# A change to a kernel

A Trainium2 kernel in Tile for eight cores. Each change is traced through the code before it is run; then its result is given, and at the end why.

## The inputs

From the reference program:

~~~python
D_MODEL = 1024
BATCH = 1
SEQ = 1024
DEPTH = 1
SSM_D_INNER = D_MODEL
SSM_HEAD_DIM = 64
SSM_HEADS = SSM_D_INNER // SSM_HEAD_DIM
SSM_GROUPS = 4
SSM_STATE = 128
SSM_CONV = 4
SSM_CHUNK = 128
SSM_CONV_DIM = SSM_D_INNER + 2 * SSM_GROUPS * SSM_STATE
ATT_D = D_MODEL
ATT_HEAD_DIM = 64
ATT_HEADS = ATT_D // ATT_HEAD_DIM
ATT_BLOCK = 128
RMS_EPS = 1e-6
IN_SPLITS = (SSM_D_INNER, SSM_CONV_DIM, SSM_HEADS, ATT_D, ATT_D, ATT_D, ATT_HEADS, ATT_D, D_MODEL, D_MODEL)
IN_COLS = SSM_D_INNER + SSM_CONV_DIM + SSM_HEADS + 4 * ATT_D + ATT_HEADS + 2 * D_MODEL
kernel_name = 'hybrid_ssd_fox_gated_merge'
_drawn_inputs = setup_float32
def setup_float32(seed: int = 0) -> dict:
    key = jax.random.key(0)
    ks = jax.random.split(key, 16)
    f32 = jnp.float32
    nl = DEPTH
    nrm = jax.random.normal
    x = nrm(ks[0], (BATCH, SEQ, D_MODEL), f32)
    pre_norm_g = 1.0 + 0.05 * nrm(ks[1], (nl, D_MODEL), f32)
    w_in = nrm(ks[2], (nl, D_MODEL, IN_COLS), f32) * D_MODEL ** -0.5
    conv_w = nrm(ks[3], (nl, SSM_CONV, SSM_CONV_DIM), f32) * SSM_CONV ** -0.5
    conv_b = 0.02 * nrm(ks[4], (nl, SSM_CONV_DIM), f32)
    dt0 = jnp.exp(jax.random.uniform(ks[5], (nl, SSM_HEADS), f32, minval=math.log(1e-3), maxval=math.log(1e-1)))
    dt_bias = dt0 + jnp.log(-jnp.expm1(-dt0))
    a_log = jnp.log(jax.random.uniform(ks[6], (nl, SSM_HEADS), f32, minval=1.0, maxval=16.0))
    d_skip = 1.0 + 0.1 * nrm(ks[7], (nl, SSM_HEADS), f32)
    ssm_norm_g = 1.0 + 0.05 * nrm(ks[8], (nl, SSM_D_INNER), f32)
    fgate_b = jax.random.uniform(ks[9], (nl, ATT_HEADS), f32, minval=1.0, maxval=4.0)
    w_branch_ssm = nrm(ks[10], (nl, SSM_D_INNER, D_MODEL), f32) * SSM_D_INNER ** -0.5
    w_branch_att = nrm(ks[11], (nl, ATT_D, D_MODEL), f32) * ATT_D ** -0.5
    w_out = nrm(ks[12], (nl, D_MODEL, D_MODEL), f32) * D_MODEL ** -0.5
    post_norm_g = 1.0 + 0.05 * nrm(ks[13], (nl, D_MODEL), f32)
    return {'x': x, 'pre_norm_g': pre_norm_g, 'w_in': w_in, 'conv_w': conv_w, 'conv_b': conv_b,
            'dt_bias': dt_bias, 'a_log': a_log, 'd_skip': d_skip, 'ssm_norm_g': ssm_norm_g,
            'fgate_b': fgate_b, 'w_branch_ssm': w_branch_ssm, 'w_branch_att': w_branch_att,
            'w_out': w_out, 'post_norm_g': post_norm_g}
def setup_float32(seed=0):
    import zlib
    import numpy as np
    out = dict(_drawn_inputs(seed))
    spreads = {}
    factors = {'conv_b': 2.977}
    for name, (base, spread) in spreads.items():
        noise = np.random.default_rng([zlib.crc32(name.encode()), seed]).standard_normal(out[name].shape)
        drawn = base * np.exp(spread * noise) if base else spread * noise
        out[name] = __import__('jax').numpy.asarray(drawn.astype(out[name].dtype))
    for name, factor in factors.items():
        out[name] = (out[name] * factor).astype(out[name].dtype)
    return out
def setup_inputs():
    return {k: jnp.asarray(v).astype(jnp.bfloat16) for k, v in setup_float32(0).items()}
~~~

## The kernel

This version passes the check below.

~~~python
from contextlib import ExitStack
import concourse.bass as bass
import concourse.tile as tile
from concourse import mybir
from concourse.libnrt import PhysicalAddress
from concourse.replica_groups import get_dma_mask_from_physical, logical_to_physical_core_id
F32 = mybir.dt.float32
BF = mybir.dt.bfloat16
ACT = mybir.ActivationFunctionType
ALU = mybir.AluOpType
AX = mybir.AxisListType
T = 1024
KT = 8
EPS = 1e-6
O_Z, O_XS, O_B, O_C, O_DT = 0, 1024, 2048, 2560, 3072
O_Q, O_K, O_V, O_F, O_ZA, O_GS, O_GA = 3088, 4112, 5136, 6160, 6176, 7200, 8224
def input_shard_spec():
    c8 = ("core_a", "core_b", "hbm")
    return {
        "dt_bias": (None, c8),
        "a_log": (None, c8),
        "d_skip": (None, c8),
        "fgate_b": (None, c8),
    }
class Ordered:
    def __init__(self, tc, engine):
        self._tc, self._engine = tc, engine
    def __getattr__(self, name):
        call = getattr(self._engine, name)
        def issue(*args, **kwargs):
            return self._tc.keep_in_program_order(call(*args, **kwargs))
        return issue
def kernel(tc: tile.TileContext, ins: dict, outs: list) -> None:
    nc = tc.nc
    pe, dve, act, pool, sp = (Ordered(tc, e) for e in (nc.tensor, nc.vector, nc.scalar, nc.gpsimd, nc.sync))
    win, out, x2 = ins["w_in"][0], outs[0], ins["x"][0]
    pid = nc.partition_id()
    grp = pid // 2
    bc = (pid % 2) * 512 + grp * 128
    groups = [list(range(8))]
    with (
        tc.sbuf_pool(name="sb", bufs=1) as sb,
        tc.psum_pool(name="ps", bufs=1) as ps,
        ExitStack() as exchanges,
    ):
        _n = [0]
        def S(shape, dt=BF, tag=None, bufs=1):
            _n[0] += 1
            return sb.tile(shape, dt, name=f"t{_n[0]}", tag=tag or f"t{_n[0]}", bufs=bufs)
        def P(tag, shape, dt):
            _n[0] += 1
            return ps.tile(list(shape), dt, name=f"p{_n[0]}", tag=tag, bufs=2)
        def P1(shape=(128, 512), dt=F32):
            return P("b1", shape, dt)
        def PM(shape=(128, 512), dt=F32):
            return P("mm", shape, dt)
        def P2(shape=(128, 1024), dt=F32):
            return P("b2", shape, dt)
        def load_cols(off, n, idx, width=None, tag=None):
            t = S([128, KT, width or n], tag=tag)
            sp.dma_start(out=t[:, :, 0:n], in_=win[:, bass.ds(idx * n + off, n)].rearrange("(k p) c -> p k c", p=128))
            return t
        xb = [S([128, 1024], BF, tag=f"pk{b}", bufs=2) for b in range(8)]
        rows_g = S([8, 128])
        rows = S([18, 128])
        act.dma_start(out=rows_g[:], in_=ins["pre_norm_g"][0].rearrange("(k p) -> k p", p=128))
        def load_x(bs):
            for b in bs:
                sp.dma_start(out=xb[b][:], in_=x2[b * 128:(b + 1) * 128, :])
        load_x(range(4))
        wv = S([128, KT, 132])
        hp = S([128, 6])
        for i, off in enumerate((O_DT, O_F)):
            sp.dma_start(out=wv[:, :, 128 + 2 * i:130 + 2 * i], in_=win[:, bass.ds(pid * 2 + off, 2)].rearrange("(k p) c -> p k c", p=128))
        sp.dma_start(out=wv[:, :, 0:128], in_=win[:, bass.ds(pid * 128 + O_V, 128)].rearrange("(k p) c -> p k c", p=128))
        load_x(range(4, 8))
        w_q = load_cols(O_Q, 128, pid, tag="w_q")
        w_k = load_cols(O_K, 128, pid, tag="w_k")
        for i, nm_ in enumerate(("dt_bias", "fgate_b", "a_log")):
            sp.dma_start(out=hp[:, 2 * i:2 * i + 2], in_=ins[nm_][0:1, :].to_broadcast([128, 2]))
        sp.dma_start(out=rows[0:8, :], in_=ins["ssm_norm_g"][0].rearrange("(k p) -> k p", p=128))
        for i, cols in enumerate((bass.ds(pid * 128, 128), bass.ds(bc + 1024, 128))):
            sp.dma_start(out=rows[8 + 4 * i:12 + 4 * i, :], in_=ins["conv_w"][0][:, cols])
            sp.dma_start(out=rows[16 + i:17 + i, :], in_=ins["conv_b"][0:1, cols])
        dsk16 = S([128, 1])
        for h in range(2):
            sp.dma_start(out=dsk16[h * 64:(h + 1) * 64, :], in_=ins["d_skip"][0:1, h:h + 1].to_broadcast([64, 1]))
        w_bc = S([128, KT, 128], tag="w_B")
        sp.dma_start(out=w_bc[:], in_=win[:, bass.ds(bc + O_B, 128)].rearrange("(k p) c -> p k c", p=128))
        w_xs = load_cols(O_XS, 128, pid, tag="w_xs")
        w_z = load_cols(O_Z, 128, pid, tag="w_z")
        w_za = load_cols(O_ZA, 128, pid, tag="w_za")
        w_g = S([128, KT, 2048], tag="w_g")
        for k in range(0, KT, 2):
            sp.dma_start(out=w_g[:, k:k + 2, :], in_=win[k * 128:(k + 2) * 128, O_GS:O_GS + 2048].rearrange("(k p) c -> p k c", p=128))
        w_bs = S([128, KT, 1024], tag="w_bs")
        w_ba = S([128, KT, 1024])
        for t, nm_ in ((w_bs, "w_branch_ssm"), (w_ba, "w_branch_att")):
            for k in range(0, KT, 4):
                sp.dma_start(out=t[:, k:k + 4, :], in_=ins[nm_][0][k * 128:(k + 4) * 128, :].rearrange("(k p) c -> p k c", p=128))
        x_own = [[S([128, 256]) for _ in range(2)] for _ in range(2)]
        pg_b = S([128, 256])
        for j in range(4):
            js = slice(j * 32, (j + 1) * 32)
            for c in range(2):
                for i in range(2):
                    sp.dma_start(out=x_own[c][i][js, :], in_=x2[bass.ds(pid * 64 + c * 512 + i * 32, 32), j * 256:(j + 1) * 256])
            sp.dma_start(out=pg_b[js, :], in_=ins["post_norm_g"][0:1, j * 256:(j + 1) * 256].to_broadcast([32, 256]))
        ident = S([128, 128])
        tri = S([128, 128])
        mask_qk = S([128, 128])
        mask_kq = S([128, 128])
        for t in (ident, tri, mask_qk, mask_kq):
            dve.memset(t[:], 0.0)
        pool.affine_select(out=ident[:], in_=ident[:], compare_op=ALU.not_equal, fill=1.0, base=0, pattern=[[-1, 128]], channel_multiplier=1)
        warm_w = S([128, 512])
        dve.memset(warm_w[:], 0.0)
        nhalf = S([128, 8], F32)
        dve.memset(nhalf[:], -0.5)
        warm = S([128, 1], F32)
        dve.memset(warm[:], 0.0)
        act.activation(warm[:], warm[:], ACT.Sqrt)
        eps = S([128, 2], F32)
        dve.memset(eps[:, 0:1], EPS)
        dve.memset(eps[:, 1:2], 4 * EPS)
        ones = S([128, 128])
        dve.memset(ones[:], 1.0)
        vx = S([128, 8, 2, 65])
        dve.memset(vx[:, :, :, 64], 1.0)
        lfc = [S([128, 2, 9, 2], F32) for _ in range(2)]
        for t in lfc:
            dve.memset(t[:, 1, 0, :], 0.0)
        csr = S([128, 128])
        dve.memset(csr[:], 0.0)
        nfs = S([128, 2, 8, 4])
        dve.memset(nfs[:, :, :, 3], 1.0)
        nm = [S([128, 8, 4]) for _ in range(2)]
        for h in range(2):
            dve.memset(nm[h][:, :, 0:3], 1.0)
        raws = [S([128, 3 + T], tag=f"raw{i}") for i in range(2)]
        for r_ in raws:
            dve.memset(r_[:, 0:3], 0.0)
        QA = [S([128, T]) for _ in range(2)]
        KA = [S([128, T]) for _ in range(2)]
        ys_r = S([128, 8, 128])
        ya_r = [S([128, 8, 64]) for _ in range(2)]
        BC = S([128, 2, T])
        cc = exchanges.enter_context(tc.collective(replica_groups=groups, shared_outs=[BC[:], ys_r[:], ya_r[0][:], ya_r[1][:]], sems=4))
        pw = PM()
        def warm_up(n):
            for _ in range(n):
                pe.matmul(pw[:], lhsT=warm_w[:, 0:128], rhs=warm_w[:], start=True, stop=True)
        warm_up(8)
        hT = S([128, KT, T], tag="hT")
        ssx = S([128, 8], F32)
        rsx = S([128, 8], F32)
        junk_a = S([128, 1024], tag="junk")
        junk_v = S([128, 1024], tag="yt")
        smalls = S([128, 32], F32)
        def sq_a(b, c0=0, acc=None):
            act.activation(junk_a[:, c0:1024], xb[b][:, c0:1024], ACT.Square, accum_out=ssx[:, b:b + 1] if acc is None else acc)
        def sq_v(b, c1=1024, acc=None):
            dve.scalar_tensor_tensor(out=junk_v[:, 0:c1], in0=xb[b][:, 0:c1], scalar=1.0, in1=xb[b][:, 0:c1], op0=ALU.mult, op1=ALU.mult, accum_out=ssx[:, b:b + 1] if acc is None else acc)
        def root(a, b, bias=None):
            act.activation(rsx[:, a:b], ssx[:, a:b], ACT.Sqrt, scale=1.0 / 1024, bias=eps[:, 0:1] if bias is None else bias)
        def recip(a, b):
            dve.reciprocal(rsx[:, a:b], rsx[:, a:b])
        def scale(b):
            dve.tensor_scalar(out=xb[b][:], in0=xb[b][:], scalar1=rsx[:, b:b + 1], scalar2=None, op0=ALU.mult)
        def transposes(half, k, on_act):
            pt = (P1, P2, PM)[k % 3]((128, 512), BF)
            for j in range(4):
                pe.transpose(pt[:, j * 128:(j + 1) * 128], xb[half * 4 + j][:, k * 128:(k + 1) * 128], ident[:])
            dst = hT[:, k, half * 512:(half + 1) * 512]
            if on_act:
                act.activation(dst, pt[:], ACT.Copy, scale=smalls[:, k:k + 1])
            else:
                dve.tensor_scalar(out=dst, in0=pt[:], scalar1=smalls[:, k:k + 1], scalar2=None, op0=ALU.mult)
        u = S([128, 8, 4], F32)
        def vproj(b):
            pv = (PM if b % 2 else P1)()
            for k in range(KT):
                pe.matmul(pv[:, 0:132], lhsT=hT[:, k, b * 128:(b + 1) * 128], rhs=wv[:, k, :], start=(k == 0), stop=(k == KT - 1))
            act.copy(vx[:, b, :, 0:64], pv[:, 0:128].rearrange("p (h d) -> p h d", h=2))
            act.copy(u[:, b, :], pv[:, 128:132])
        def proj_part(p, w, half, ks):
            for k in ks:
                pe.matmul(p[:], lhsT=w[:, k, :], rhs=hT[:, k, half * 512:(half + 1) * 512], start=(k == 0), stop=(k == KT - 1))
        def proj(w, half):
            p = PM()
            proj_part(p, w, half, range(KT))
            return p
        def qproj(half):
            sl = slice(half * 512, (half + 1) * 512)
            p = proj(w_q, half)
            act.activation(QA[0][0:64, sl], p[0:64, :], ACT.Copy, scale=0.125)
            dve.tensor_scalar(out=QA[1][0:64, sl], in0=p[64:128, :], scalar1=0.125, scalar2=None, op0=ALU.mult)
        def k_evac(p, half):
            sl = slice(half * 512, (half + 1) * 512)
            act.copy(KA[0][0:64, sl], p[0:64, :])
            act.copy(KA[1][0:64, sl], p[64:128, :])
        e3 = S([128, 2], F32)
        psm = P1()
        pe.matmul(psm[:, 0:8], lhsT=rows_g[:], rhs=ident[0:8, 0:8], start=True, stop=True)
        warm_up(6)
        sq_a(0)
        root(0, 1)
        sq_v(1)
        recip(0, 1)
        scale(0)
        sq_a(2)
        sq_v(3, 512, e3[:, 0:1])
        dve.tensor_scalar(out=e3[:, 1:2], in0=e3[:, 0:1], scalar1=1.0 / 1024, scalar2=EPS, op0=ALU.mult, op1=ALU.add)
        root(1, 3)
        sq_a(3, 512)
        recip(1, 3)
        root(3, 4, e3[:, 1:2])
        scale(1)
        act.copy(smalls[:, 0:8], psm[:, 0:8])
        act.activation(xb[2][:], xb[2][:], ACT.Copy, scale=rsx[:, 2:3])
        recip(3, 4)
        scale(3)
        for k in range(8):
            transposes(0, k, k in (1, 4, 6))
        sq_a(4)
        sq_a(5)
        sq_v(6)
        sq_v(7)
        root(4, 6)
        root(6, 8)
        recip(4, 8)
        scale(4)
        scale(5)
        for b in range(4):
            vproj(b)
        act.activation(warm[:], warm[:], ACT.Exp)
        scale(6)
        scale(7)
        pool.affine_select(out=tri[:], in_=tri[:], compare_op=ALU.is_gt, fill=1.0, base=0, pattern=[[-1, 128]], channel_multiplier=1)
        for h in range(2):
            pool.memset(QA[h][64:67, :], 1.0)
        pool.affine_select(out=mask_qk[:], in_=mask_qk[:], compare_op=ALU.is_ge, fill=-1e30, base=0, pattern=[[-1, 128]], channel_multiplier=1)
        pool.affine_select(out=mask_kq[:], in_=mask_kq[:], compare_op=ALU.is_ge, fill=-1e30, base=0, pattern=[[1, 128]], channel_multiplier=-1)
        qproj(0)
        pk0 = proj(w_k, 0)
        act.copy(KA[0][0:64, 0:512], pk0[0:64, :])
        for k in range(8):
            transposes(1, k, k in (1, 3, 5, 7))
        dve.tensor_copy(KA[1][0:64, 0:512], pk0[64:128, :])
        psm = PM()
        pe.matmul(psm[:, 0:18], lhsT=rows[:], rhs=ident[0:18, 0:18], start=True, stop=True)
        for b in range(4, 8):
            vproj(b)
        dve.tensor_copy(smalls[:, 8:26], psm[:, 0:18])
        dg = S([128, 8, 128])
        for i in (4, 5, 6, 7, 0, 1, 2, 3):
            pool.tensor_scalar(out=dg[:, i, :], in0=ident[:], scalar1=smalls[:, 16 + i:17 + i], scalar2=None, op0=ALU.mult)
        quarter = S([128, 32], F32)
        dve.tensor_reduce(out=quarter[:], in_=ident[:].rearrange("p (g t) -> p t g", t=32), op=ALU.add, axis=AX.X)
        dve.tensor_scalar(out=quarter[:], in0=quarter[:], scalar1=1.0 / 1024, scalar2=None, op0=ALU.mult)
        sel = S([128, 16])
        dve.tensor_tensor(out=sel[:], in0=ident[:, 0:16], in1=ident[:, 32:48], op=ALU.add)
        dve.tensor_tensor(out=sel[:], in0=sel[:], in1=ident[:, 64:80], op=ALU.add)
        same_t = S([128, 128], F32)
        pool.tensor_copy(same_t[:].rearrange("p (g t) -> p g t", t=32), quarter[:].unsqueeze(1).to_broadcast([128, 4, 32]))
        dsk = S([128, 1], F32)
        pool.tensor_copy(dsk[:], dsk16[:])
        dve.tensor_tensor(out=u[:], in0=u[:], in1=hp[:, 0:4].unsqueeze(1).to_broadcast([128, 8, 4]), op=ALU.add)
        ua = S([128, 32], F32)
        uf = u[:].rearrange("p b c -> p (b c)")
        act.activation(ua[:], uf, ACT.Abs)
        act.activation(ua[:], ua[:], ACT.Exp, scale=-1.0)
        aexp = S([128, 2], F32)
        act.activation(aexp[:], hp[:, 4:6], ACT.Exp)
        act.activation(ua[:], ua[:], ACT.Ln, bias=1.0)
        ua3 = ua[:].rearrange("p (b c) -> p b c", c=4)
        dt = S([128, 8, 2], F32)
        lf = lfc[0][:, 0, 0:8, :]
        da = S([128, 8, 2], F32)
        dve.scalar_tensor_tensor(out=dt[:], in0=u[:, :, 0:2], scalar=0.0, in1=ua3[:, :, 0:2], op0=ALU.max, op1=ALU.add)
        dve.scalar_tensor_tensor(out=lf, in0=u[:, :, 2:4], scalar=0.0, in1=ua3[:, :, 2:4], op0=ALU.min, op1=ALU.subtract)
        for h in range(2):
            dve.tensor_scalar(out=da[:, :, h], in0=dt[:, :, h], scalar1=aexp[:, h:h + 1], scalar2=-1.0, op0=ALU.mult, op1=ALU.mult)
        daf = da[:].rearrange("p b h -> p (b h)")
        dtf = dt[:].rearrange("p b h -> p (b h)")
        def split_steps(src, shape, parts):
            res = [S([128] + shape) for _ in range(parts)]
            rest = [src] + [S([128] + shape, F32)[:] for _ in range(parts - 1)]
            steps = []
            for i in range(parts):
                steps.append(lambda i=i: dve.tensor_copy(res[i][:], rest[i]))
                if i + 1 < parts:
                    steps.append(lambda i=i: dve.tensor_tensor(out=rest[i + 1], in0=rest[i], in1=res[i][:], op=ALU.subtract))
            return res, steps
        def prefix_steps():
            steps = [lambda: dve.tensor_copy(lfc[1][:, 1, 1:9, :], lfc[0][:, 0, 0:8, :])]
            cur = 1
            for d in (1, 2, 4):
                a, b = lfc[cur][:, 1], lfc[1 - cur][:, 1]
                steps.append(lambda a=a, b=b, d=d: (
                    dve.tensor_copy(b[:, 1:1 + d, :], a[:, 1:1 + d, :]),
                    dve.tensor_tensor(out=b[:, 1 + d:9, :], in0=a[:, 1 + d:9, :], in1=a[:, 1:9 - d, :], op=ALU.add)))
                cur = 1 - cur
            return steps
        def alternate(x, y):
            for i in range(max(len(x), len(y))):
                for z in (x, y):
                    if i < len(z):
                        z[i]()
        d2, d_steps = split_steps(daf, [16], 2)
        alternate(d_steps, prefix_steps())
        qproj(1)
        act.activation(warm[:], warm[:], ACT.Exp)
        pk1 = proj(w_k, 1)
        pcr = P1()
        for i in range(2):
            pe.matmul(pcr[0:16, 0:128], lhsT=d2[i][:], rhs=tri[:], start=(i == 0), stop=(i == 1))
        pcs = P1()
        for i in range(2):
            pe.matmul(pcs[:, 0:16], lhsT=tri[:], rhs=d2[i][:], start=(i == 0), stop=(i == 1))
        k_evac(pk1, 1)
        crest = S([128, 128], F32)
        l3, l_steps = split_steps(lfc[0][:, :, 0:8, :].rearrange("p a b h -> p a (b h)"), [2, 16], 3)
        alternate([
            lambda: dve.tensor_copy(csr[0:16, :], pcr[0:16, 0:128]),
            lambda: dve.tensor_tensor(out=crest[0:16, :], in0=pcr[0:16, 0:128], in1=csr[0:16, :], op=ALU.subtract),
            lambda: dve.tensor_copy(csr[32:48, :], crest[0:16, :]),
            lambda: dve.tensor_tensor(out=crest[0:16, :], in0=crest[0:16, :], in1=csr[32:48, :], op=ALU.subtract),
            lambda: dve.tensor_copy(csr[64:80, :], crest[0:16, :]),
        ], l_steps)
        cs = S([128, 16], F32)
        dve.tensor_copy(cs[:], pcs[:, 0:16])
        def forget_rows():
            pf = P1()
            for a, t in enumerate((tri, ones)):
                for i in range(3):
                    pe.matmul(pf[:, 0:16], lhsT=t[:], rhs=l3[i][:, a, :], start=(a == 0 and i == 0), stop=(a == 1 and i == 2))
            nf = [pf[:, 0:16].rearrange("p (b h) -> p h b", h=2)] + [S([128, 2, 8], F32)[:] for _ in range(2)]
            dve.tensor_scalar(out=nfs[:, :, :, 0], in0=nf[0], scalar1=-1.0, scalar2=None, op0=ALU.mult)
            dve.scalar_tensor_tensor(out=nf[1], in0=nf[0], scalar=-1.0, in1=nfs[:, :, :, 0], op0=ALU.mult, op1=ALU.subtract)
            dve.tensor_copy(nfs[:, :, :, 1], nf[1])
            dve.tensor_tensor(out=nf[2], in0=nf[1], in1=nfs[:, :, :, 1], op=ALU.subtract)
            dve.tensor_copy(nfs[:, :, :, 2], nf[2])
        seg = S([128, 2, T], F32, tag="seg")
        ecs = S([128, 2, T], tag="ecs")
        te = S([128, 16], F32)
        dec = S([128, 16], F32)
        def decays(h, half):
            pb = P1()
            for c4 in range(4):
                c = half * 4 + c4
                pe.matmul(pb[:, c4 * 128:(c4 + 1) * 128], lhsT=sel[0:80, c * 2 + h:c * 2 + h + 1].to_broadcast([80, 128]), rhs=csr[0:80, :], start=True, stop=True)
            act.activation(ecs[:, h, half * 512:(half + 1) * 512], pb[:], ACT.Exp)
            for c4 in range(4):
                c = half * 4 + c4
                j = c * 2 + h
                dve.tensor_scalar(out=seg[:, h, c * 128:(c + 1) * 128], in0=pb[:, c4 * 128:(c4 + 1) * 128], scalar1=cs[:, j:j + 1], scalar2=0.0, op0=ALU.subtract, op1=ALU.min)
            ends = pb[:].rearrange("p (c l) -> p c l", l=128)[:, :, 127]
            cs_v = cs[:].rearrange("p (c h) -> p h c", h=2)[:, h, half * 4:(half + 1) * 4]
            dve.tensor_tensor(out=te[:].rearrange("p (c h) -> p h c", h=2)[:, h, half * 4:(half + 1) * 4], in0=ends, in1=cs_v, op=ALU.subtract)
            dve.tensor_copy(dec[:].rearrange("p (c h) -> p h c", h=2)[:, h, half * 4:(half + 1) * 4], ends)
        def to_rows(dst, cols, pr):
            for b in range(4):
                for g in range(2):
                    pe.matmul(pr[g * 64:g * 64 + 4, b * 128:(b + 1) * 128], lhsT=cols(g * 4 + b), rhs=ident[:], start=True, stop=True)
            for g in range(2):
                act.copy(dst[64:68, g * 512:(g + 1) * 512], pr[g * 64:g * 64 + 4, :])
        def frow(h):
            to_rows(KA[h], lambda b: nfs[:, h, b, :], PM())
        def raw(i, w, half):
            p = proj(w, half)
            act.copy(raws[i][:, 3 + half * 512:3 + (half + 1) * 512], p[:])
        xsT, bcT = S([128, T]), S([128, T])
        BT, CT = BC[:, 0, :], BC[:, 1, :]
        pconv = {}
        def convs(i):
            for half in range(2):
                pc = pconv[i, half] = (PM if half else P1)()
                for j in range(4):
                    pe.matmul(pc[:], lhsT=dg[:, i * 4 + j, :], rhs=raws[i][:, j + half * 512:j + half * 512 + 512], start=(j == 0), stop=(j == 3))
        def silus(i):
            for half in range(2):
                act.activation((xsT, bcT)[i][:, half * 512:(half + 1) * 512], pconv[i, half][:], ACT.Silu, bias=smalls[:, 24 + i:25 + i])
        szT = S([128, T])
        szaT = S([128, T])
        def gateproj(w, o, half):
            p = proj(w, half)
            act.activation(o[:, half * 512:(half + 1) * 512], p[:], ACT.Silu)
        def maxpass(h, qb):
            p = P2()
            w = (qb + 1) * 128
            for c0 in range(0, w, 512):
                c1 = min(w, c0 + 512)
                last = c1 == w
                pe.matmul(p[:, c0:c1], lhsT=QA[h][0:67, qb * 128:(qb + 1) * 128], rhs=KA[h][0:67, c0:c1], start=True, stop=not last)
                if last:
                    pe.matmul(p[:, qb * 128:w], lhsT=ident[:], rhs=mask_qk[:], start=False, stop=True)
            dve.tensor_reduce(out=nm[h][:, qb, 3:4], in_=p[:, 0:w], op=ALU.max, axis=AX.X, negate=True)
        def maxrow(h):
            to_rows(QA[h], lambda b: nm[h][:, b, :], P2((128, 512)))
        steps = [(h, qb) for h in range(2) for qb in range(8)]
        def maxsteps(n):
            for _ in range(n):
                maxpass(*steps.pop(0))
        decay = S([128, 2, T], tag="dcy")
        raw(1, w_bc, 0)
        forget_rows()
        decays(0, 0)
        raw(1, w_bc, 1)
        frow(0)
        decays(0, 1)
        raw(0, w_xs, 0)
        maxsteps(1)
        decays(1, 0)
        act.activation(decay[:, 0, :], seg[:, 0, :], ACT.Exp)
        raw(0, w_xs, 1)
        maxsteps(1)
        frow(1)
        decays(1, 1)
        maxsteps(2)
        act.activation(te[:], te[:], ACT.Exp)
        act.activation(dec[:], dec[:], ACT.Exp)
        act.activation(decay[:, 1, :], seg[:, 1, :], ACT.Exp)
        w2 = S([128, 16], F32)
        dve.tensor_tensor(out=w2[:], in0=te[:], in1=dtf, op=ALU.mult)
        convs(1)
        silus(1)
        for arm in tc.SwitchCoreId([mybir.EngineType.Pool]):
            rank, arrivals = arm.logical % 8, 0
            me = logical_to_physical_core_id(arm.logical, arm.node_id_4)
            for member in (arm.logical, arm.logical - rank + (rank ^ 1)):
                phys = logical_to_physical_core_id(member, arm.node_id_4)
                dst = PhysicalAddress.from_phys(phys, node_id=arm.node_id_4)
                cc.remote_dma(BC[:, rank % 2, :], bcT[:], remote_sem=cc.sems[3], pid=dst.pnc, routing_id=dst.rid, dma_engine_mask=get_dma_mask_from_physical(arm.pa.phys, phys))
                arrivals += bin(get_dma_mask_from_physical(phys, me)).count("1")
            cc.wait_inc(cc.sems[3], arrivals, acquire=[BC[:]])
        maxsteps(2)
        convs(0)
        maxsteps(1)
        silus(0)
        maxsteps(1)
        gateproj(w_z, szT, 0)
        maxrow(0)
        hown = S([128, KT, 128], tag="raw0")
        for c in range(2):
            dve.tensor_copy(hown[:, :, c * 64:(c + 1) * 64], hT[:, :, bass.ds(pid * 64 + c * 512, 64)])
        ptx = P1((128, 1024), BF)
        for c in range(8):
            pe.transpose(ptx[:, c * 128:(c + 1) * 128], xsT[:, c * 128:(c + 1) * 128], ident[:])
        xdt = S([128, 16, 64], tag="w_xs")
        xde = S([128, 16, 64], tag="w_B")
        px3 = ptx[:].rearrange("p (c f) -> p c f", f=64)
        dve.tensor_tensor(out=xde[:], in0=px3, in1=w2[:].unsqueeze(2).to_broadcast([128, 16, 64]), op=ALU.mult)
        maxsteps(1)
        dve.tensor_tensor(out=xdt[:], in0=px3, in1=dtf.unsqueeze(2).to_broadcast([128, 16, 64]), op=ALU.mult)
        ptb = P1((128, 1024), BF)
        for c in range(8):
            pe.transpose(ptb[:, c * 128:(c + 1) * 128], BT[:, c * 128:(c + 1) * 128], ident[:])
        Bt = S([128, 1024], tag="w_C")
        act.copy(Bt[:], ptb[:])
        gateproj(w_z, szT, 1)
        maxsteps(1)
        G, CE = decay, ecs
        for h in range(2):
            pool.tensor_tensor(out=CE[:, h, :], in0=CT, in1=ecs[:, h, :], op=ALU.mult)
        cbm = S([128, T], tag="w_q")
        for half in range(2):
            pcb = P1()
            for c4 in range(4):
                c = half * 4 + c4
                pe.matmul(pcb[:, c4 * 128:(c4 + 1) * 128], lhsT=BT[:, c * 128:(c + 1) * 128], rhs=CT[:, c * 128:(c + 1) * 128], start=True, stop=True)
            dve.tensor_tensor(out=cbm[:, half * 512:(half + 1) * 512].rearrange("p (c l) -> p c l", l=128), in0=pcb[:].rearrange("p (c l) -> p c l", l=128), in1=tri[:].unsqueeze(1).to_broadcast([128, 4, 128]), op=ALU.mult)
        gateproj(w_za, szaT, 0)
        psts = [P1(), P1()]
        for c in range(8):
            pe.matmul(psts[c // 4][:, (c % 4) * 128:(c % 4 + 1) * 128], lhsT=Bt[:, c * 128:(c + 1) * 128], rhs=xde[:, 2 * c:2 * c + 2, :].rearrange("p a b -> p (a b)"), start=True, stop=True)
        prevf = S([128, 8, 128], F32, tag="seg")
        prevb = S([128, 8, 128], tag="w_k")
        dve.tensor_copy(prevf[:, 1, :], psts[0][:, 0:128])
        maxsteps(2)
        for c in range(2, 8):
            for h in range(2):
                hs = slice(h * 64, (h + 1) * 64)
                j = (c - 1) * 2 + h
                dve.scalar_tensor_tensor(out=prevf[:, c, hs], in0=prevf[:, c - 1, hs], scalar=dec[:, j:j + 1], in1=psts[(c - 1) // 4][:, (c - 1) % 4 * 128 + h * 64:(c - 1) % 4 * 128 + (h + 1) * 64], op0=ALU.mult, op1=ALU.add)
        gateproj(w_za, szaT, 1)
        act.activation(warm[:], warm[:], ACT.Exp)
        act.copy(prevb[:, 1:8, :], prevf[:, 1:8, :])
        maxsteps(2)
        for h in range(2):
            dve.tensor_tensor(out=G[:, h, :], in0=cbm[:], in1=decay[:, h, :], op=ALU.mult)
        tg = S([128, 16, 128], tag="tgate")
        def gate(q):
            p = PM()
            for j in range(4):
                m = q * 4 + j
                for k in range(KT):
                    pe.matmul(p[:, j * 128:(j + 1) * 128], lhsT=w_g[:, k, m * 128:(m + 1) * 128], rhs=hown[:, k, :], start=(k == 0), stop=(k == KT - 1))
            act.activation(tg[:, q * 4:(q + 1) * 4, :], p[:].rearrange("p (a b) -> p a b", b=128), ACT.Tanh, scale=0.5)
        oa = S([128, 8, 128])
        yaT = [S([128, 512], tag=f"ya{c}") for c in range(2)]
        Pk = {}
        pos = {}
        def scores(c, h, pr):
            p = P2()
            e0 = max(0, pr * 256 - c * 512)
            diag = pr * 256 >= c * 512
            for i in range(2):
                kb = 2 * pr + i
                f0 = e0 + 128 * i if diag else e0
                pe.matmul(p[:, i * 512 + f0:(i + 1) * 512], lhsT=KA[h][0:68, kb * 128:(kb + 1) * 128], rhs=QA[h][0:68, c * 512 + f0:(c + 1) * 512], start=True, stop=not diag)
                if diag:
                    pe.matmul(p[:, i * 512 + f0:i * 512 + f0 + 128], lhsT=ident[:], rhs=mask_kq[:], start=False, stop=True)
            tag = pr + 2 * h if c == 0 else (pr + 4 * (1 - h))
            e = S([128, 1024], BF, tag=f"pk{tag}", bufs=2)
            if diag:
                for i in range(2):
                    act.activation(e[:, i * 512 + e0 + 128 * i:(i + 1) * 512], p[:, i * 512 + e0 + 128 * i:(i + 1) * 512], ACT.Exp)
            else:
                act.activation(e[:], p[:], ACT.Exp)
            Pk[c, h, pr] = e
        def pv(c, h, qbs):
            if (c, h) not in pos:
                pos[c, h] = P1((128, 4, 65))
            po = pos[c, h]
            for qb in qbs:
                for kb in range(qb + 1):
                    o = (kb % 2) * 512 + (qb - 4 * c) * 128
                    pe.matmul(po[:, qb % 4, :], lhsT=Pk[c, h, kb // 2][:, o:o + 128], rhs=vx[:, kb, h, :], start=(kb == 0), stop=(kb == qb))
            if qbs[-1] % 4 < 3:
                return
            rec = S([128, 4], F32, tag="rec", bufs=2)
            dve.reciprocal(rec[:], po[:, :, 64])
            dve.tensor_tensor(out=oa[:, 4 * c:4 * c + 4, h * 64:(h + 1) * 64], in0=po[:, :, 0:64], in1=rec[:].unsqueeze(2).to_broadcast([128, 4, 64]), op=ALU.mult)
        def send_att(c):
            pt = P1((128, 512), BF)
            for j in range(4):
                pe.transpose(pt[:, j * 128:(j + 1) * 128], oa[:, 4 * c + j, :], ident[:])
            dve.tensor_tensor(out=yaT[c][:], in0=pt[:], in1=szaT[:, c * 512:(c + 1) * 512], op=ALU.mult)
            cc.remote_dma_broadcast_einops(ya_r[c][:], yaT[c][:], remote_sem=cc.sems[1 + c], rearrange="R p (S t) -> S p R t")
            cc.wait_inc(cc.sems[1 + c], 16, acquire=[ya_r[c][:]])
        yT = S([128, 8, 2, 64], tag="w_z")
        def ssd_out(half):
            py = P1()
            for h in range(2):
                hs = slice(h * 64, (h + 1) * 64)
                for c4 in range(4):
                    c = half * 4 + c4
                    o = py[hs, c4 * 128:(c4 + 1) * 128]
                    pe.matmul(o, lhsT=xdt[:, 2 * c + h, :], rhs=G[:, h, c * 128:(c + 1) * 128], start=True, stop=(c == 0))
                    if c > 0:
                        pe.matmul(o, lhsT=prevb[:, c, hs], rhs=CE[:, h, c * 128:(c + 1) * 128], start=False, stop=True)
            sl = slice(half * 512, (half + 1) * 512)
            yt = S([128, 512], tag="yt")
            dve.scalar_tensor_tensor(out=yt[:], in0=xsT[:, sl], scalar=dsk[:, 0:1], in1=py[:], op0=ALU.mult, op1=ALU.add)
            dve.tensor_tensor(out=yT[:, :, half, :], in0=yt[:].rearrange("p (s t) -> p s t", t=64), in1=szT[:, sl].rearrange("p (s t) -> p s t", t=64), op=ALU.mult)
        w_o = S([128, KT, 1024], tag="hT")
        for k in range(0, KT, 4):
            sp.dma_start(out=w_o[:, k:k + 4, :], in_=ins["w_out"][0][k * 128:(k + 4) * 128, :].rearrange("(k p) c -> p k c", p=128))
        gate(0)
        scores(0, 0, 0)
        maxsteps(1)
        gate(1)
        maxsteps(1)
        scores(0, 0, 1)
        ssd_out(0)
        ssd_out(1)
        cc.remote_dma_broadcast_einops(ys_r[:], yT[:].rearrange("p s c t -> p (s c t)"), remote_sem=cc.sems[0], rearrange="R p (S t) -> S p R t")
        cc.wait_inc(cc.sems[0], 16, acquire=[ys_r[:]])
        maxrow(1)
        scores(1, 0, 0)
        pv(0, 0, [0, 1, 2, 3])
        gate(2)
        scores(1, 0, 1)
        scores(0, 1, 0)
        sq = S([128, 8, 128], tag="w_B")
        dve.tensor_tensor(out=sq[:], in0=ys_r[:], in1=ys_r[:], op=ALU.mult)
        pss = PM()
        for g in range(4):
            for i in range(2):
                pe.matmul(pss[:, g:g + 1], lhsT=sq[:, 2 * g + i, :], rhs=ones[:, 0:1], start=(i == 0), stop=(i == 1))
        rg4 = S([128, 4], F32)
        dve.tensor_scalar(out=rg4[:], in0=pss[:, 0:4], scalar1=1.0 / 256, scalar2=EPS, op0=ALU.mult, op1=ALU.add)
        pool.tensor_tensor(out=rg4[:], in0=rg4[:], in1=nhalf[:, 0:4], op=ALU.pow)
        gate(3)
        rdg = S([128, 4, 128], tag="yt")
        for g in range(4):
            dve.tensor_scalar(out=rdg[:, g, :], in0=ident[:], scalar1=rg4[:, g:g + 1], scalar2=None, op0=ALU.mult)
        rg = PM()
        for g in range(4):
            pe.matmul(rg[:, g * 128:(g + 1) * 128], lhsT=ones[:], rhs=rdg[:, g, :], start=True, stop=True)
        yn = S([128, 8, 128], tag="w_C")
        for r in range(8):
            dve.scalar_tensor_tensor(out=yn[:, r, :], in0=ys_r[:, r, :], scalar=smalls[:, 8 + r:9 + r], in1=rg[:, (r // 2) * 128:(r // 2 + 1) * 128], op0=ALU.mult, op1=ALU.mult)
        scores(0, 1, 1)
        scores(1, 0, 2)
        pv(0, 1, [0, 1, 2, 3])
        scores(1, 0, 3)
        ms = S([128, 8, 128], tag="w_q")
        def branch_mm(p, w, rhs, half, js):
            for j in js:
                m = half * 4 + j
                for k in range(KT):
                    pe.matmul(p[:, j, :], lhsT=w[:, k, m * 128:(m + 1) * 128], rhs=rhs[:, k, :], start=(k == 0), stop=(k == KT - 1))
        def ssm_gate(p, half):
            sl = slice(half * 4, (half + 1) * 4)
            dve.scalar_tensor_tensor(out=ms[:, sl, :], in0=tg[:, sl, :], scalar=1.0, in1=p[:], op0=ALU.add, op1=ALU.mult)
        p = PM((128, 4, 128))
        branch_mm(p, w_bs, yn, 0, range(4))
        ssm_gate(p, 0)
        send_att(0)
        scores(1, 1, 0)
        pv(1, 0, [4, 5])
        scores(1, 1, 1)
        pv(1, 0, [6, 7])
        scores(1, 1, 2)
        scores(1, 1, 3)
        act.activation(warm[:], warm[:], ACT.Sqrt)
        p = PM((128, 4, 128))
        branch_mm(p, w_bs, yn, 1, range(2))
        pv(1, 1, [4, 5])
        pv(1, 1, [6, 7])
        branch_mm(p, w_bs, yn, 1, range(2, 4))
        send_att(1)
        ssm_gate(p, 1)
        exchanges.close()
        mT = [[S([128, 4, 64], tag=f"mT{c}{i}") for i in range(2)] for c in range(2)]
        pab = {}
        def att_mm(c, half, js, p):
            for j in js:
                pab[c, half, j] = p
            branch_mm(p, w_ba, ya_r[c], half, js)
        def merge(c, half, j0=0, j1=4):
            ts = slice(c * 64, (c + 1) * 64)
            js = slice(half * 4 + j0, half * 4 + j1)
            t = mT[c][half][:, j0:j1, :]
            dve.scalar_tensor_tensor(out=t, in0=tg[:, 8 + half * 4 + j0:8 + half * 4 + j1, ts], scalar=1.0, in1=pab[c, half, j0][:, j0:j1, :], op0=ALU.add, op1=ALU.mult)
            dve.tensor_tensor(out=t, in0=t, in1=ms[:, js, ts], op=ALU.add)
        of = [[S([128, 256], tag=f"of{c}{i}") for i in range(2)] for c in range(2)]
        pos_o = {}
        def out_proj(c, i, half):
            if half == 0:
                pos_o[c, i] = P1((128, 256))
            po = pos_o[c, i]
            for k in range(half * 4, half * 4 + 4):
                for j in range(4):
                    pe.matmul(po[j * 32:(j + 1) * 32, :], lhsT=mT[c][half][:, k % 4, i * 32:(i + 1) * 32], rhs=w_o[:, k, j * 256:(j + 1) * 256], start=(k == 0), stop=(k == KT - 1))
        sss, rss = {}, {}
        rc = {}
        def square(c, i):
            sss[c, i] = S([128, 1], F32)
            act.activation(junk_a[:, 0:256], pos_o[c, i][:], ACT.Square, accum_out=sss[c, i][:])
        def scaled(c, i):
            rc[c, i] = S([128, 256], F32, tag="rc", bufs=2)
            dve.tensor_tensor(out=rc[c, i][:], in0=pos_o[c, i][:], in1=pg_b[:], op=ALU.mult)
        def row_scale(c, i):
            pq = P2((128, 4))
            pe.matmul(pq[:, 0:1], lhsT=same_t[:], rhs=sss[c, i][:], start=True, stop=True)
            rss[c, i] = S([128, 1], F32)
            act.activation(rss[c, i][:], pq[:, 0:1], ACT.Sqrt, bias=eps[:, 1:2])
        def post_norm(c, i):
            rs = S([128, 1], F32)
            dve.reciprocal(rs[:], rss[c, i][:])
            dve.scalar_tensor_tensor(out=of[c][i][:], in0=rc[c, i][:], scalar=rs[:, 0:1], in1=x_own[c][i][:], op0=ALU.mult, op1=ALU.add)
        o_r = [S([128, 8, 256], tag=t) for t in ("w_g", "dcy", "seg", "ecs")]
        scrap = S([1, 64])
        def send(cc, c, i):
            o2 = out[0][c * 512:(c + 1) * 512, :].rearrange("(r s t) f -> s t r f", s=2, t=32)[i]
            last = c == 1 and i == 1
            engines = [mybir.EngineType.Pool, mybir.EngineType.SP] + ([mybir.EngineType.Activation] if last else [])
            for arm in tc.SwitchCoreId(engines):
                rank = arm.logical % 8
                phys = logical_to_physical_core_id(arm.logical - rank, arm.node_id_4)
                dst = PhysicalAddress.from_phys(phys, node_id=arm.node_id_4)
                mask = get_dma_mask_from_physical(arm.pa.phys, phys)
                sem = cc.sems[2 * c + i]
                cc.remote_dma(o_r[2 * c + i][:, rank, :], of[c][i][:], remote_sem=sem, pid=dst.pnc, routing_id=dst.rid, dma_engine_mask=mask, local_sem=cc.sems[4 + 2 * c + i])
                if rank == 0:
                    arrivals = sum(
                        bin(get_dma_mask_from_physical(logical_to_physical_core_id(arm.logical + r, arm.node_id_4), phys)).count("1")
                        for r in range(8)
                    )
                    cc.wait_inc(sem, arrivals, acquire=[o_r[2 * c + i][:]])
                    for j in range(4):
                        q = nc.scalar if last and j % 2 else nc.sync
                        q.dma_start(out=o2[:, :, j * 256:(j + 1) * 256], in_=o_r[2 * c + i][j * 32:(j + 1) * 32])
                if last:
                    for k in range(4):
                        cc.wait_inc(cc.sems[4 + k], bin(mask).count("1"), acquire_for_writing=[of[k // 2][k % 2][:]], block_collective=True)
                if rank == 7 and not last:
                    for j in range(4):
                        nc.sync.dma_start(out=scrap[0:1, j * 16:(j + 1) * 16], in_=x2[0:1, 0:16])
        with tc.collective(replica_groups=groups, shared_outs=[t[:] for t in o_r], sems=8) as cc:
            att_mm(0, 0, range(4), PM((128, 4, 64)))
            merge(0, 0)
            att_mm(0, 1, range(4), PM((128, 4, 64)))
            merge(0, 1)
            out_proj(0, 0, 0)
            out_proj(0, 1, 0)
            out_proj(0, 0, 1)
            square(0, 0)
            scaled(0, 0)
            out_proj(0, 1, 1)
            square(0, 1)
            scaled(0, 1)
            p = PM((128, 4, 64))
            att_mm(1, 0, range(2), p)
            row_scale(0, 0)
            post_norm(0, 0)
            send(cc, 0, 0)
            att_mm(1, 0, range(2, 4), p)
            merge(1, 0)
            att_mm(1, 1, range(2), PM((128, 4, 64)))
            merge(1, 1, 0, 2)
            row_scale(0, 1)
            att_mm(1, 1, range(2, 4), P2((128, 4, 64)))
            merge(1, 1, 2, 4)
            post_norm(0, 1)
            send(cc, 0, 1)
            out_proj(1, 0, 0)
            out_proj(1, 0, 1)
            square(1, 0)
            scaled(1, 0)
            out_proj(1, 1, 0)
            row_scale(1, 0)
            post_norm(1, 0)
            send(cc, 1, 0)
            out_proj(1, 1, 1)
            square(1, 1)
            scaled(1, 1)
            row_scale(1, 1)
            post_norm(1, 1)
            send(cc, 1, 1)
~~~

## The check

Each version is built for the chip and then run in the instruction-level simulator with its race detector on. The run must end, and the outputs must be finite and agree with the reference within bounds. A version can fail by a data race, a semaphore race, a deadlock, NaN or inf, wrong values, a read of memory that it has not written, or a refusal by the build. The simulator fills memory that was never written with NaN and refuses most reads of bytes that still belong to an earlier tile. Tile gives a tile its slot at its first write; tiles of one tag take their slots in the order in which the code first writes them, while other ready work may be reordered; a deadlock over slots is found when the kernel is built.

## Change 1, to the kernel above

~~~diff
--- before.py
+++ after.py
@@ -223,16 +223,16 @@
         for k in range(8):
             transposes(0, k, k in (1, 4, 6))
         sq_a(4)
+        sq_v(6)
+        for b in range(3):
+            vproj(b)
         sq_a(5)
-        sq_v(6)
         sq_v(7)
-        root(4, 6)
-        root(6, 8)
+        vproj(3)
+        root(4, 8)
         recip(4, 8)
         scale(4)
         scale(5)
-        for b in range(4):
-            vproj(b)
         act.activation(warm[:], warm[:], ACT.Exp)
         scale(6)
         scale(7)
@@ -243,15 +243,14 @@
         pool.affine_select(out=mask_kq[:], in_=mask_kq[:], compare_op=ALU.is_ge, fill=-1e30, base=0, pattern=[[1, 128]], channel_multiplier=-1)
         qproj(0)
         pk0 = proj(w_k, 0)
-        act.copy(KA[0][0:64, 0:512], pk0[0:64, :])
+        k_evac(pk0, 0)
+        psm = PM()
+        pe.matmul(psm[:, 0:18], lhsT=rows[:], rhs=ident[0:18, 0:18], start=True, stop=True)
         for k in range(8):
             transposes(1, k, k in (1, 3, 5, 7))
-        dve.tensor_copy(KA[1][0:64, 0:512], pk0[64:128, :])
-        psm = PM()
-        pe.matmul(psm[:, 0:18], lhsT=rows[:], rhs=ident[0:18, 0:18], start=True, stop=True)
+        dve.tensor_copy(smalls[:, 8:26], psm[:, 0:18])
         for b in range(4, 8):
             vproj(b)
-        dve.tensor_copy(smalls[:, 8:26], psm[:, 0:18])
         dg = S([128, 8, 128])
         for i in (4, 5, 6, 7, 0, 1, 2, 3):
             pool.tensor_scalar(out=dg[:, i, :], in0=ident[:], scalar1=smalls[:, 16 + i:17 + i], scalar2=None, op0=ALU.mult)
~~~

### Trace

1. The diff, hunk by hunk.
- Hunk 1 moves `sq_v(6)` up and places `vproj(0..2)` between `sq_a(4)` and `sq_a(5)`, with `vproj(3)` after `sq_v(7)`. It fuses `root(4, 6)` and `root(6, 8)` into `root(4, 8)`. Touched: `ssx`, `rsx`, `junk_a`, `junk_v`, `vx`, `u`, PSUM tags b1 and mm.
- Hunk 2 replaces the early ACT copy and late DVE copy of `pk0` by `k_evac(pk0, 0)`. The second `psm` (mm) and its matmul move ahead of `transposes(1, k)`, and its copy into `smalls[:, 8:26]` moves ahead of `vproj(4..7)`.

2. Statistics. `root(4, 8)` reads `ssx[:, 4:8]`. Are all four columns written by then? Column 4 comes from `sq_a(4)`, 6 from `sq_v(6)`, 5 from `sq_a(5)` and 7 from `sq_v(7)`, all traced earlier. The two DVE columns reach ACT through a dependency that Tile tracks. `recip(4, 8)` follows and `scale(4)` to `scale(7)` read `rsx[:, b:b + 1]`. Columns 0:4 are not touched. The bias is `eps[:, 0:1]` as before, and 4 output columns are the same arithmetic as 2 plus 2.

3. Can the moved `vproj` make a wait cycle? `vproj(0)` reads `hT[:, k, 0:128]`, `vproj(2)` columns 256:384, `vproj(3)` 384:512; all lie in half 0, written by `transposes(0, k)` for k = 0..7 before. `wv` comes from SP loads. ACT now runs Square 4, two copies each for b = 0, 1, 2, Square 5, copies for b = 3, then Sqrt. PE does not need Square or Sqrt for those four blocks, so ACT waits only on PE work that can proceed. DVE runs `sq_v(6)`, `sq_v(7)`, then waits in `recip(4, 8)` for ACT. Neither square waits on ACT's later work. No cycle.

4. PSUM slots there: b = 0 and 2 use b1, b = 1 and 3 use mm, each evacuated by its own `act.copy` pair before later ACT work. The first `psm` in b1 was drained by `act.copy(smalls[:, 0:8], psm[:, 0:8])` before the half-0 transposes.

5. `k_evac(pk0, 0)` has `sl` = 0:512. It writes `KA[0][0:64, 0:512]` from `p[0:64]` and `KA[1][0:64, 0:512]` from `p[64:128]`. These are the destinations and sources of the two removed copies. ACT may read PSUM and write SBUF according to the Trainium skill's page on PSUM, and both starts lie on quadrant boundaries. Rows 64:68 of `KA` are written elsewhere, in `to_rows`, and ones in `QA` stay put.

6. The mm tag has `bufs=2`. First writes now run: qproj's p, `pk0`, `psm`, transposes k = 2, k = 5, then `vproj(5)`. `psm` can take the slot of qproj's p after its ACT and DVE reads. The DVE read sits behind `recip(4, 8)` and the scales, which need no later PE work.

7. Does holding `psm` across the transposes deadlock? Its only reader, `dve.tensor_copy(smalls[:, 8:26], psm[:, 0:18])`, follows k = 6's DVE evacuation, so `psm` keeps one slot throughout. k = 2 takes `pk0`'s slot, freed by the two ACT copies that precede k = 1's ACT evacuation. k = 5 needs a slot: k = 2's is freed by DVE, since 2 is not in (1, 3, 5, 7), and that evacuation precedes k = 5. A strict rotation would instead give k = 5 `psm`'s slot and hang. Tile allocates from a free pool. The old code confirms that: there `pk0` was held past all eight transposes by a late DVE copy, with k = 2 and k = 5 sharing the other slot. The new order holds exactly one mm slot likewise; closed.

8. Transposes k = 0, 3, 6 use b1 and k = 1, 4, 7 use b2; neither tag is held by `psm` or `pk0`. After the copy to `smalls`, `vproj(5)` and `vproj(7)` find mm free.

9. The moved matmul reads `rows` over 18 partitions. Loads fill 0:8, 8:12, 12:16, 16 and 17; all are SP DMAs traced earlier with fresh destinations, so PE waits for them without a loop. Output 0:18 is written with `start=True, stop=True` and read as 0:18. The write to `smalls[:, 8:26]` is disjoint from columns 0:8 that the transposes read, and it precedes `dg`, which reads 16 to 23, and the biases at 24 and 25.

10. Semaphores of the collectives, pool tags in SBUF, and the tensors sent are unchanged; no new SBUF tile exists.

11. Forecast: no fault found. The riskiest new access is `psm` held across the half-1 transposes; it closes because k = 2's `dve.tensor_scalar(out=dst, in0=pt[:], ...)` frees the other slot before k = 5. The version should pass.

Verdict before the run: it passes the check (chance of passing: 95 in 100).

### Result

The version passed the check.

## Why change 1 passed

A near version deadlocked:

~~~text
concourse.bass_interp.DeadlockException: Deadlock detected!
Tile p81_433 (needed by I-434, InstMatmult from kernel.py::31) is waiting for a slot of tag 'mm' of pool 'ps' (bufs=2); all of that tag's slots are held by p77_409, p78_419.
Tile t178_2496 (needed by I-2497, InstDMACopy from kernel.py::31) is waiting for a slot of tag 'hT' of pool 'sb' (bufs=1); all of that tag's slots are held by t55_251.
If the tiles on a line above must be live at the same time, raise bufs= for their tag or give some of them another tag.
Core 0, ins I-435, InstMatmult from kernel.py::31 deadlocked waiting for instruction I-434, InstMatmult from kernel.py::31 to start in instruction I-435
[cut]
~~~

From that version to this one:

~~~diff
--- before.py
+++ after.py
@@ -244,5 +244,5 @@
         qproj(0)
         pk0 = proj(w_k, 0)
-        act.copy(KA[0][0:64, 0:512], pk0[0:64, :])
+        k_evac(pk0, 0)
         psm = PM()
         pe.matmul(psm[:, 0:18], lhsT=rows[:], rhs=ident[0:18, 0:18], start=True, stop=True)
@@ -252,5 +252,4 @@
         for b in range(4, 8):
             vproj(b)
-        dve.tensor_copy(KA[1][0:64, 0:512], pk0[64:128, :])
         dg = S([128, 8, 128])
         for i in (4, 5, 6, 7, 0, 1, 2, 3):
~~~

The tightest place is PSUM tag `mm` with `bufs=2` during `transposes(1, k, ...)`. In this version `psm` is filled before those transposes and read by `dve.tensor_copy(smalls[:, 8:26], psm[:, 0:18])` after them, so it holds one slot throughout. k = 2 and k = 5 also take `mm`, so the other slot must come back from `pk0`. `k_evac(pk0, 0)` puts both reads of `pk0` on ACT before any of these transposes.

The near version read only rows 0:64 there. The last reader of `pk0`, `dve.tensor_copy(KA[1][0:64, 0:512], pk0[64:128, :])`, stood after `vproj(4..7)`. Its message has `p81_433` waiting for `mm`, held by `p77_409` and `p78_419`. Counting the calls of `S` and `P` in the code, which share one counter, `p77` is `pk0` and `p78` is `psm`; after `p79` for k = 0 in `b1` and `p80` for k = 1 in `b2`, `p81` is the tile of k = 2. The same count makes `hT` tile 55, as the message has it. Both releases came after the transposes in program order, hence the cycle. The `hT` line likely follows from the same block: `w_o` waits for the old `hT`.

The original kernel also held `pk0` late, but created `psm` after the transposes, leaving a slot for k = 2 and k = 5. The rule comes from the message: a tile gets no slot while live tiles hold all of its tag's slots.

On a chip. No chip run of this version is shown, and a pass in the simulator leaves that open.

The trace in hindsight. The forecast was right. Step 7 decided it: `psm` keeps one `mm` slot, `pk0` gives back the other through its two ACT copies, and k = 2's DVE evacuation frees it again for k = 5. The recount agrees: `(P1, P2, PM)[k % 3]` sends only k = 2 and 5 to `mm`. Step 7's doubt about strict rotation is settled by the pass: by the trace's own order, rotation would give k = 5 the slot of `psm` and hang. The doubt in step 3 about a cycle through the moved `vproj` is settled for the simulator. No step rested on left-out lines; `pk0`, which step 7 names as held late in the old code, is one of the two holders in the near version.

To carry over. When a PSUM tile's allocation is moved ahead of a loop that uses the same tag, list every tile live across the loop with its last reader, and check that fewer than `bufs` of them remain.
